# A change to a kernel

A Trainium2 kernel in Tile. Each change is traced through the code before it is run; then its result is given, and at the end why.

## The inputs

From the reference program:

~~~python
D_MODEL = 1024
BATCH = 1
SEQ = 1024
DEPTH = 1
HEAD_DIM = 64
SB_HEADS = 8
SB_WIDTH = SB_HEADS * HEAD_DIM
CONV_GROUPS = 4
CONV_WIDTH_CH = CONV_GROUPS * HEAD_DIM
MEM_HEADS = 4
MEM_WIDTH = MEM_HEADS * HEAD_DIM
MIX_WIDTH = SB_WIDTH + CONV_WIDTH_CH + MEM_WIDTH
N_MEM = 256
CONV_K = 3
SB_BLOCK = 128
EPS = 1e-6
SPLIT_POINTS = [
    SB_WIDTH,
    2 * SB_WIDTH,
    3 * SB_WIDTH,
    3 * SB_WIDTH + CONV_WIDTH_CH,
    3 * SB_WIDTH + 2 * CONV_WIDTH_CH,
    3 * SB_WIDTH + 3 * CONV_WIDTH_CH,
    3 * SB_WIDTH + 3 * CONV_WIDTH_CH + MEM_WIDTH,
]
PROJ_WIDTH = 3 * SB_WIDTH + 3 * CONV_WIDTH_CH + MEM_WIDTH + MIX_WIDTH
kernel_name = "hymba_sbattn_shortconv_memxattn"
_first_inputs = setup_inputs
_narrow_inputs = setup_inputs
~~~

The reference program's inputs, by name, type and shape:

~~~text
x: float32 [1, 1024, 1024]
mem: float32 [1, 256, 1024]
g_in: float32 [1, 1024]
w_in: float32 [1, 1024, 3584]
conv_w: float32 [1, 3, 256]
conv_b: float32 [1, 256]
g_mem: float32 [1, 1024]
w_mem_kv: float32 [1, 1024, 512]
g_sb_out: float32 [1, 512]
g_conv_out: float32 [1, 256]
g_mem_out: float32 [1, 256]
w_out: float32 [1, 1024, 1024]
g_final: float32 [1024]
~~~

## The kernel

This version passes the check below.

~~~python
from contextlib import ExitStack
from itertools import chain
import concourse.bass as bass
import concourse.tile as tile
from concourse import mybir
from concourse._compat import with_exitstack
F32 = mybir.dt.float32
F32R = mybir.dt.float32r
BF16 = mybir.dt.bfloat16
AF = mybir.ActivationFunctionType
ALU = mybir.AluOpType
AX = mybir.AxisListType
P = 128
T = 1024
D = 1024
KC = D // P
TB = T // P
NMEM = 256
EPS = 1e-6
QSCALE = 0.125
RATIO = (1.87, 1.87, 1.87, 1.87, 1.66, 1.66, 1.4, 1.4, 1.4, 1.4, 2.5, 2.5)
H = 512
@with_exitstack
def hymba_kernel(ctx, tc, xT, xr, wp, wv, memT, memr, wmem, cols, eye, wout, gfin, out):
    nc = tc.nc
    PSUM = bass.MemoryType.PSUM
    const = ctx.enter_context(tc.tile_pool(name="const", bufs=1))
    xpool = ctx.enter_context(tc.tile_pool(name="xpool", bufs=16))
    wring = ctx.enter_context(tc.tile_pool(name="wring", bufs=2))
    stg = ctx.enter_context(tc.tile_pool(name="stg", bufs=3))
    vyp = ctx.enter_context(tc.tile_pool(name="vyp", bufs=1))
    ps_pj = ctx.enter_context(tc.tile_pool(name="ps_pj", bufs=2, space=PSUM))
    ps_z = ctx.enter_context(tc.tile_pool(name="ps_z", bufs=1, space=PSUM))
    ps_tr = ctx.enter_context(tc.tile_pool(name="ps_tr", bufs=1, space=PSUM))
    ps_av = ctx.enter_context(tc.tile_pool(name="ps_av", bufs=1, space=PSUM))
    uid = [0]
    def nm(s):
        uid[0] += 1
        return f"{s}_{uid[0]}"
    def pj_tile():
        return ps_pj.tile([P, 2 * H], F32, tag="pj", name=nm("pj"))
    def z_tile():
        return ps_z.tile([P, 2 * H], F32, tag="z", name=nm("z"))
    def tr_tile():
        return ps_tr.tile([P, H], F32, tag="tr", name=nm("tr"))
    def av_tile():
        return ps_av.tile([P, H], F32, tag="av", name=nm("av"))
    def stage(shape=None, dt=F32):
        return stg.tile(shape or [P, T], dt, tag="stg", name=nm("stg"))
    def slot(n, shape, dt, name):
        return vyp.tile(shape, dt, tag=f"s{n}", name=nm(name))
    def f(ap):
        return ap.bitcast(F32)
    col = const.tile([P, 32], F32, name="col")
    gin = lambda k: col[:, k : k + 1]
    gmem = lambda k: col[:, 8 + k : 9 + k]
    gout = lambda c: col[:, 16 + c : 17 + c]
    cw = lambda cc, i: col[:, 24 + 3 * cc + i : 25 + 3 * cc + i]
    cb = lambda cc: col[:, 30 + cc : 31 + cc]
    M = const.tile([P, T], BF16, name="mask")
    ident = const.tile([P, P], F32, name="ident")
    nhalf = const.tile([P, 8], F32, name="nhalf")
    nc.vector.memset(nhalf, -0.5)
    ones = const.tile([P, 2], F32R, name="ones")
    onesf = const.tile([P, 2], F32, name="onesf")
    nc.vector.memset(onesf, 1.0)
    nc.vector.tensor_copy(ones, onesf)
    rstd = const.tile([P, TB], F32, name="rstd")
    rq = const.tile([P, TB], F32, name="rq")
    nrq = const.tile([P, TB], F32, name="nrq")
    rb = const.tile([P, T], F32, name="rb")
    rstdm = const.tile([P, 2], F32, name="rstdm")
    rg = const.tile([P, 3, TB], F32, name="rg")
    sums = const.tile([P, TB], F32, name="sums")
    sumsm = const.tile([P, 2], F32, name="sumsm")
    gsum = [const.tile([P, TB], F32, name=f"gsum{g}") for g in range(3)]
    def inv_rms(dst, src, width, n):
        nc.vector.tensor_scalar(dst, src, 1.0 / n, EPS, op0=ALU.mult, op1=ALU.add)
        nc.gpsimd.tensor_tensor(dst, dst, nhalf[:, 0:width], op=ALU.pow)
    def load_w(src, shape):
        hi = wring.tile(shape, F32R, tag="whi", name=nm("whi"))
        lo = wring.tile(shape, F32R, tag="wlo", name=nm("wlo"))
        raw = wring.tile(shape, F32, tag="wraw", name=nm("wraw"), bufs=1)
        nc.sync.dma_start(out=raw, in_=src)
        nc.scalar.copy(hi, raw)
        nc.gpsimd.tensor_tensor(lo, raw, f(hi), op=ALU.subtract)
        return hi, lo
    def row_stats(j):
        xs = xsp.tile([P, T], F32, tag="xs", name=nm("xs"))
        nc.sync.dma_start(out=xs, in_=xr[j])
        nc.scalar.activation(xs, xs, AF.Square, accum_out=sums[:, j : j + 1])
    xh, xl = [], []
    vps = []
    for _ in range(2):
        t = pj_tile()
        vps += [t[:, 0:H], t[:, H : 2 * H]]
    t = z_tile()
    vps += [t[:, 0:H], t[:, H : 2 * H]]
    vps += [tr_tile(), av_tile()]
    nc.sync.dma_start(out=col, in_=cols)
    start = ExitStack()
    xsp = start.enter_context(tc.tile_pool(name="xsp", bufs=6))
    wsp = start.enter_context(tc.tile_pool(name="wsp", bufs=3))
    xrows = []
    for k in range(KC):
        h = xpool.tile([P, T], F32R, tag="X", name=nm("xh"))
        l = xpool.tile([P, T], F32R, tag="X", name=nm("xl"))
        xs = xsp.tile([P, T], F32, tag="xs", name=nm("xs"))
        nc.sync.dma_start(out=xs, in_=xT[k])
        ws, wh, wl = (wsp.tile([P, H], d, tag=t, name=nm(t))
                      for t, d in (("ws", F32), ("wsh", F32R), ("wsl", F32R)))
        nc.sync.dma_start(out=ws, in_=wv[k])
        nc.scalar.copy(wh, ws)
        nc.gpsimd.tensor_tensor(wl, ws, f(wh), op=ALU.subtract)
        nc.scalar.activation(h, xs, AF.Copy, scale=gin(k))
        nc.vector.scalar_tensor_tensor(l, xs, gin(k), f(h), op0=ALU.mult, op1=ALU.subtract)
        xh.append(h)
        xl.append(l)
        passes = [(a, j) for a in range(3) for j in range(TB)]
        if k == KC - 1:
            passes = [(a, j) for j in range(TB) for a in range(3)]
        for a, j in passes:
            xx, ww = ((h, wh), (h, wl), (l, wh))[a]
            nc.tensor.matmul(vps[j], lhsT=xx[:, j * P : (j + 1) * P], rhs=ww,
                             start=(k == 0 and a == 0), stop=(k == KC - 1 and a == 2))
        if k:
            row_stats(k - 1)
    nc.sync.dma_start(out=ident, in_=eye)
    row_stats(KC - 1)
    inv_rms(rstd, sums, TB, D)
    nc.vector.tensor_scalar(rq, rstd, QSCALE, None, op0=ALU.mult)
    nc.vector.tensor_scalar(nrq, rstd, -QSCALE, None, op0=ALU.mult)
    vh = [[None, None] for _ in range(4)]
    for p in range(4):
        for hf in range(2):
            vh[p][hf] = slot(2 * p + hf, [P, 4, 2, P], F32R, "vh")
    for j in range(TB):
        v3 = vps[j].rearrange("p (h d) -> p h d", d=64)
        for p in range(4):
            dst = vh[p][j // 4][:, j % 4]
            src = v3[:, 2 * p : 2 * p + 2, :]
            nc.scalar.activation(dst[:, :, 0:64], src, AF.Copy, scale=rstd[:, j : j + 1])
            nc.vector.scalar_tensor_tensor(dst[:, :, 64:128], src, rstd[:, j : j + 1],
                                           f(dst[:, :, 0:64]), op0=ALU.mult, op1=ALU.subtract)
    rps = z_tile()
    for j in range(TB):
        nc.tensor.matmul(rps[:, j * P : (j + 1) * P],
                         lhsT=rstd[:, j : j + 1].broadcast_to([P, P]), rhs=ident,
                         start=True, stop=True)
    nc.scalar.copy(rb, rps)
    queue = []
    ready = []
    def prefetch():
        if queue:
            src, shape = queue.pop(0)
            ready.append(load_w(src, shape))
    def next_w():
        if not ready:
            prefetch()
        w = ready.pop(0)
        prefetch()
        return w
    def proj():
        wh, wl = next_w()
        ps = pj_tile()
        for k in range(KC):
            for a, (ww, xx) in enumerate(((wh, xh), (wh, xl), (wl, xh))):
                for hf in range(2):
                    nc.tensor.matmul(ps[:, hf * H : (hf + 1) * H], lhsT=ww[:, k, :],
                                     rhs=xx[k][:, hf * H : (hf + 1) * H],
                                     start=(k == 0 and a == 0), stop=(k == KC - 1 and a == 2))
            yield 1.3
        return ps
    start.close()
    nc.vector.memset(M, 0.0)
    nc.vector.tensor_copy(M[:, 1 : P + 1], ident)
    attn = ExitStack()
    qkp = attn.enter_context(tc.tile_pool(name="qkp", bufs=2))
    stack = attn.enter_context(tc.tile_pool(name="stack", bufs=2))
    sgp = attn.enter_context(tc.tile_pool(name="sgp", bufs=2))
    fp = attn.enter_context(tc.tile_pool(name="fp", bufs=2))
    wtp = attn.enter_context(tc.tile_pool(name="wtp", bufs=2))
    small = attn.enter_context(tc.tile_pool(name="small", bufs=4))
    def head_stacks(dst, src, a):
        top, bot = slice(0, 64), slice(64, 128)
        hs, ls = (top, bot) if a == 0 else (bot, top)
        nc.scalar.copy(dst[hs], src[hs])
        nc.vector.tensor_tensor(dst[ls], src[hs], f(dst[hs]), op=ALU.subtract)
    def q_stacks(qf, a):
        q = stack.tile([P, T], F32R, tag="q", name=nm("q"))
        qs = stack.tile([P, T], F32R, tag="qs", name=nm("qs"))
        head_stacks(q, qf, a)
        nc.sync.dma_start(out=f(qs[0:64]), in_=f(q[64:128]))
        nc.sync.dma_start(out=f(qs[64:128]), in_=f(q[0:64]))
        return q, qs
    def evac_rb(ps, dst=None):
        s = stage() if dst is None else dst
        nc.vector.tensor_tensor(s, ps, rb, op=ALU.mult)
        return s
    def transposed(blocks):
        n0 = P if blocks[0] is None else 0
        tr = tr_tile()
        for i, blk in enumerate(blocks):
            if blk is not None:
                nc.tensor.transpose(tr[:, i * P : (i + 1) * P], blk, ident)
        wh = wtp.tile([P, H], F32R, tag="wth", name=nm("wth"))
        wl = wtp.tile([P, H], F32R, tag="wtl", name=nm("wtl"))
        if n0:
            nc.gpsimd.memset(f(wh[:, 0:P]), 0.0)
            nc.gpsimd.memset(f(wl[:, 0:P]), 0.0)
        nc.scalar.copy(wh[:, n0:], tr[:, n0:])
        nc.vector.tensor_tensor(wl[:, n0:], tr[:, n0:], f(wh[:, n0:]), op=ALU.subtract)
        return wh, wl
    def values(av, w2, lhs, first, last):
        for j2 in range(2):
            for a, w in enumerate(w2):
                nc.tensor.matmul(av[:, 0:256], lhsT=lhs[j2], rhs=w[:, 256 * j2 : 256 * j2 + 256],
                                 start=(first and j2 == 0 and a == 0), stop=(last and j2 == 1 and a == 1))
    def put_y(y, av, a, t0):
        own, oth = (slice(0, 64), slice(64, 128)) if a == 0 else (slice(64, 128), slice(0, 64))
        tmp = small.tile([P, 256], F32, tag="avt", name=nm("avt"), bufs=2)
        nc.scalar.copy(tmp[own], av[oth, 0:256])
        for b in range(2):
            c = slice(P - b * P, 2 * P - b * P)
            nc.vector.tensor_tensor(y[own, t0 + b * P : t0 + (b + 1) * P], av[own, c], tmp[own, c],
                                    op=ALU.add)
    def interleave(first, second):
        ta, tb = sum(c for c, _ in first), sum(c for c, _ in second)
        ia = ib = 0
        ca = cb_ = 0.0
        while ia < len(first) or ib < len(second):
            if ib >= len(second) or (ia < len(first) and ca * tb <= cb_ * ta):
                ca += first[ia][0]
                yield first[ia]
                ia += 1
            else:
                cb_ += second[ib][0]
                yield second[ib]
                ib += 1
    def sb_scores(st, sp, b):
        n, j0, i = T - 256 * sp, 256 * sp, 2 * sp + b
        lo = P * b
        z = z_tile()
        m0 = lo if n > 256 else 0
        for s, qq in enumerate((st["q"], st["qs"])):
            for c0, c1 in ((m0, min(n, H)), (H, n)):
                if c1 > c0:
                    nc.tensor.matmul(z[:, c0:c1], lhsT=qq[:, i * P : (i + 1) * P],
                                     rhs=st["k"][:, j0 + c0 : j0 + c1], start=(s == 0), stop=(s == 1))
        F = fp.tile([P, T], F32, tag="F", name=nm("F"))
        sg = sgp.tile([P, T - 256 * (sp % 2)], F32, tag=f"sg{sp % 2}", name=nm("sg"))
        nc.gpsimd.memset(F[:, lo : lo + 1], 0.0)
        nc.scalar.activation(F[:, lo + 1 : n], z[:, lo : n - 1], AF.Sigmoid, scale=nrq[:, i : i + 1])
        nc.scalar.activation(sg[:, lo:n], z[:, lo:n], AF.Sigmoid, scale=rq[:, i : i + 1])
        nc.vector.tensor_tensor_scan(F[:, lo:n], F[:, lo:n], M[:, 0 : n - lo], 0.0, ALU.mult, ALU.max)
        nc.vector.tensor_tensor(sg[:, lo:n], sg[:, lo:n], F[:, lo:n], op=ALU.mult)
        st["sg", sp, b] = sg
    def sb_apply_steps(st, sp, p, a):
        nblk = TB - 2 * sp
        ng = nblk // 2
        def tr_step(g):
            sg0, sg1 = st["sg", sp, 0], st["sg", sp, 1]
            blk = lambda s, jb: s[:, jb * P : (jb + 1) * P]
            j = 2 * g
            st["w", g] = transposed([blk(sg1, j) if g else None, blk(sg0, j), blk(sg1, j + 1), blk(sg0, j + 1)])
        def av_step(g):
            if g == 0:
                st["av"] = av_tile()
            lhs = [vh[p][(2 * sp + 2 * g + j) // 4][:, (2 * sp + 2 * g + j) % 4, a, :] for j in range(2)]
            values(st["av"], st.pop(("w", g)), lhs, g == 0, g == ng - 1)
            if g == ng - 1:
                put_y(ys[p], st["av"], a, 256 * sp)
        steps = [(0.4, lambda: tr_step(0))]
        for g in range(ng):
            if g + 1 < ng:
                steps.append((0.4, lambda g=g: tr_step(g + 1)))
            steps.append((0.45, lambda g=g: av_step(g)))
        return steps
    def stats_prep(y, st):
        s, hi, lo = stage(), stage(dt=F32R), stage(dt=F32R)
        nc.scalar.activation(s, y, AF.Square)
        nc.scalar.copy(hi, s)
        nc.vector.tensor_tensor(lo, s, f(hi), op=ALU.subtract)
        st["sq"] = (hi, lo)
    def stats_sum(st, g, first):
        tr = tr_tile()
        for j in range(TB):
            for b, w in enumerate(st["sq"]):
                nc.tensor.matmul(tr[:, 2 * j : 2 * j + 2], lhsT=w[:, j * P : (j + 1) * P], rhs=ones,
                                 start=(b == 0), stop=(b == 1))
        t2 = tr[:, 0 : 2 * TB].rearrange("p (j two) -> p j two", two=2)[:, :, 0]
        if first:
            nc.vector.tensor_copy(gsum[g], t2)
        else:
            nc.vector.tensor_tensor(gsum[g], gsum[g], t2, op=ALU.add)
    def group_stats(c):
        st = {}
        g = (0, 0, 0, 0, 1, 1, 2, 2)[c]
        def total():
            stats_sum(st, g, c in (0, 4, 6))
            done.add(f"y{c}")
        defer(3.0, lambda: stats_prep(ys[c], st))
        defer(9.0, total)
    clock = [0.0]
    deferred = []
    def defer(dt, fn):
        deferred.append((clock[0] + dt, fn))
    def advance(dt):
        clock[0] += dt
        for item in [d for d in deferred if d[0] <= clock[0]]:
            deferred.remove(item)
            item[1]()
    ys = [None] * 8
    YSLOT = [8, 0, 1, 2, 9, 3, 4, 5]
    def new_y(c):
        ys[c] = slot(YSLOT[c], [P, T], F32, "y")
    def sb_unit(p, a, qk):
        st = {}
        def setup():
            if a == 0:
                new_y(p)
            st["q"], st["qs"] = q_stacks(qk[0], a)
            st["k"] = stack.tile([P, T], F32R, tag="k", name=nm("k"))
            head_stacks(st["k"], qk[1], a)
        stages = [([((T - 256 * sp) / 512 * 0.44, lambda sp=sp, b=b: sb_scores(st, sp, b)) for b in range(2)],
                   sb_apply_steps(st, sp, p, a)) for sp in range(4)]
        return setup, stages, (p if a else None)
    def mem_unit(h, qk, mkv):
        st = {}
        def setup():
            if h % 2 == 0:
                new_y(6 + h // 2)
            st["q"], st["qs"] = q_stacks(qk[h // 2], h % 2)
        def scores(tq):
            z = z_tile()
            for t4 in range(4):
                t = 4 * tq + t4
                for s, qq in enumerate((st["q"], st["qs"])):
                    nc.tensor.matmul(z[:, t4 * NMEM : (t4 + 1) * NMEM], lhsT=qq[:, t * P : (t + 1) * P],
                                     rhs=mkv[0][:, h, :], start=(s == 0), stop=(s == 1))
            z3 = z.rearrange("p (t m) -> p t m", m=NMEM)
            mx = small.tile([P, 4], F32, tag="mx", name=nm("mx"))
            sm = small.tile([P, 4], F32, tag="sm", name=nm("sm"))
            nc.vector.tensor_reduce(mx, z3, axis=AX.X, op=ALU.max)
            nc.vector.tensor_tensor(mx, mx, nrq[:, 4 * tq : 4 * tq + 4], op=ALU.mult)
            e = sgp.tile([P, 4, NMEM], F32, tag="sg0", name=nm("e"))
            for t4 in range(4):
                nc.scalar.activation(e[:, t4], z3[:, t4], AF.Exp, bias=mx[:, t4 : t4 + 1],
                                     scale=rq[:, 4 * tq + t4 : 4 * tq + t4 + 1], accum_out=sm[:, t4 : t4 + 1])
            nc.vector.reciprocal(sm, sm)
            nc.vector.tensor_tensor(e, e, sm.unsqueeze(2).broadcast_to([P, 4, NMEM]), op=ALU.mult)
            st["e", tq] = e
        def tr_step(tq, tp):
            e = st["e", tq]
            blk = lambda mb, b: e[:, 2 * tp + b, mb * P : (mb + 1) * P]
            st["w", tp] = transposed([blk(0, 1), blk(0, 0), blk(1, 1), blk(1, 0)])
        def av_step(tq, tp):
            av = av_tile()
            values(av, st.pop(("w", tp)), [mkv[1][:, mb, h, :] for mb in range(2)], True, True)
            put_y(ys[6 + h // 2], av, h % 2, 512 * tq + 256 * tp)
        stages = [([(0.9, lambda tq=tq: scores(tq))],
                   [(0.4, lambda tq=tq: tr_step(tq, 0)), (0.4, lambda tq=tq: tr_step(tq, 1)),
                    (0.45, lambda tq=tq: av_step(tq, 0)), (0.45, lambda tq=tq: av_step(tq, 1))])
                  for tq in range(2)]
        return setup, stages, (6 + h // 2 if h % 2 else None)
    def qk_proj(kinds, res):
        for kind in kinds:
            ps = yield from proj()
            dst = qkp.tile([P, T], F32, tag="qk", name=nm("qk"))
            if kind == "q":
                nc.scalar.copy(dst, ps)
            else:
                evac_rb(ps, dst)
            res.append(dst)
    def gate(c):
        ps = yield from proj()
        yield from after(f"y{c}")
        y = ys[c]
        gz = evac_rb(ps)
        sg = stage()
        nc.scalar.activation(sg, gz, AF.Sigmoid)
        nc.vector.scalar_tensor_tensor(y, y, gout(c), gz, op0=ALU.mult, op1=ALU.mult)
        nc.gpsimd.tensor_tensor(y, y, sg, op=ALU.mult)
    def after(name):
        while name not in done:
            yield None
    def mark(name):
        done.add(name)
        yield 0.0
    def conv(cc, need=None):
        ps = yield from proj()
        c1 = evac_rb(ps)
        ps = yield from proj()
        if need:
            yield from after(need)
        new_y(4 + cc)
        y = ys[4 + cc]
        cu = stage()
        nc.vector.tensor_tensor(c1, c1, rb, op=ALU.mult)
        nc.vector.tensor_tensor(cu, ps, c1, op=ALU.mult)
        nc.scalar.activation(y, cu, AF.Identity, scale=cw(cc, 2), bias=cb(cc))
        nc.vector.scalar_tensor_tensor(y[:, 0 : T - 1], cu[:, 1:T], cw(cc, 1), y[:, 0 : T - 1],
                                       op0=ALU.mult, op1=ALU.add)
        nc.vector.scalar_tensor_tensor(y[:, 0 : T - 2], cu[:, 2:T], cw(cc, 0), y[:, 0 : T - 2],
                                       op0=ALU.mult, op1=ALU.add)
        ps = yield from proj()
        bb = evac_rb(ps)
        nc.vector.tensor_tensor(y, y, bb, op=ALU.mult)
        group_stats(4 + cc)
    mem_ps = []
    def mem_chunk(k2):
        if k2 == 0:
            for j in range(2):
                xs = stage()
                nc.sync.dma_start(out=xs, in_=memr[j])
                nc.scalar.activation(xs, xs, AF.Square, accum_out=sumsm[:, j : j + 1])
            inv_rms(rstdm, sumsm, 2, D)
            mem_ps.append(pj_tile())
        ps = mem_ps[0]
        ms = stage([P, 2, NMEM])
        nc.sync.dma_start(out=ms, in_=memT[k2])
        mhl = stage([P, 4, NMEM], F32R)
        mh, ml = mhl[:, 0:2], mhl[:, 2:4]
        for kk in range(2):
            k = 2 * k2 + kk
            nc.scalar.activation(mh[:, kk], ms[:, kk], AF.Copy, scale=gmem(k))
            nc.vector.scalar_tensor_tensor(ml[:, kk], ms[:, kk], gmem(k), f(mh[:, kk]),
                                           op0=ALU.mult, op1=ALU.subtract)
        wh, wl = next_w()
        for kk in range(2):
            k = 2 * k2 + kk
            for a, (ww, mm) in enumerate(((wh, mh), (wl, mh), (wh, ml))):
                for m in range(2):
                    nc.tensor.matmul(ps[:, m * H : (m + 1) * H], lhsT=mm[:, kk, m * P : (m + 1) * P],
                                     rhs=ww[:, kk, :], start=(k == 0 and a == 0),
                                     stop=(k == KC - 1 and a == 2))
            yield 1.3
    def mem_kv(res):
        yield from after("a1")
        ps = mem_ps[0]
        mk = slot(2, [P, 4, NMEM], F32R, "mk")
        mv = slot(3, [P, 2, 4, P], F32R, "mv")
        mkf = []
        for m in range(2):
            mkf.append(small.tile([P, NMEM], F32, tag="avt", name=nm("mkf"), bufs=2))
            nc.scalar.activation(mkf[m], ps[:, m * H : m * H + NMEM], AF.Copy, scale=rstdm[:, m : m + 1])
            src = ps[:, m * H + NMEM : (m + 1) * H].rearrange("p (h d) -> p h d", d=64)
            nc.scalar.activation(mv[:, m, :, 0:64], src, AF.Copy, scale=rstdm[:, m : m + 1])
            nc.vector.scalar_tensor_tensor(mv[:, m, :, 64:128], src, rstdm[:, m : m + 1],
                                           f(mv[:, m, :, 0:64]), op0=ALU.mult, op1=ALU.subtract)
        tr = tr_tile()
        for c in range(2):
            for m in range(2):
                nc.tensor.transpose(tr[:, c * NMEM + m * P : c * NMEM + (m + 1) * P],
                                    mkf[m][:, c * P : (c + 1) * P], ident)
            for a in range(2):
                head_stacks(mk[:, 2 * c + a], tr[:, c * NMEM : (c + 1) * NMEM], a)
        res += [mk, mv]
    done = set()
    def attention(units):
        flat = []
        for n, (need, (setup, stages, last)) in enumerate(units):
            for i, (sc, ap) in enumerate(stages):
                flat.append((n, i, sc, ap))
        steps = [(0.0, units[0][0], units[0][1][0])] + [(c, None, fn) for c, fn in flat[0][2]]
        for m, (n, i, sc, ap) in enumerate(flat):
            need, (setup, stages, last) = units[n]
            if n + 1 < len(units) and i == len(stages) // 2:
                steps.append((0.0, units[n + 1][0], units[n + 1][1][0]))
            nxt = flat[m + 1][2] if m + 1 < len(flat) else []
            steps += [(c, None, fn) for c, fn in interleave(nxt, ap)]
            steps[-1] += (RATIO[n],)
            if last is not None and i == len(stages) - 1:
                steps.append((0.0, None, lambda c=last: (done.add(f"a{c}"), group_stats(c))))
        return steps
    def run(steps, bg, ratio):
        debt = 0.0
        for cost, need, fn, *r in steps:
            while debt > 0 or (need and need not in done):
                c = next(bg, None)
                if c is None:
                    assert not (need and need not in done), need
                    debt = 0.0
                    break
                advance(c)
                debt -= c
            fn()
            advance(cost)
            debt += cost * ratio
            ratio = r[0] if r else ratio
        for c in bg:
            advance(c if c is not None else 1e9)
    U = lambda n: (wp[n], [P, KC, P])
    queue += [U(0), U(4)]
    W = [(wmem[n], [P, 2, H]) for n in range(4)]
    queue += [U(n) for n in (1, 5, 12, 8, 10, 2, 6)]
    queue += [W[0], U(16), W[1], U(20), W[2], U(14), W[3], U(15)]
    queue += [U(n) for n in (17, 3, 7, 18, 13, 9, 11, 21, 22, 23, 19)]
    qk0, qk1, qk2, qk3, qm, mkv = [], [], [], [], [], []
    for _ in qk_proj("qk", qk0):
        pass
    bg = chain(
        qk_proj("qk", qk1), mark("qk1"), conv(0), qk_proj("qk", qk2), mark("qk2"),
        mem_chunk(0), gate(0), mem_chunk(1), gate(4), mem_chunk(2), qk_proj("q", qm), mem_chunk(3),
        mem_kv(mkv), qk_proj("q", qm), mark("qm"), gate(1),
        qk_proj("qk", qk3), mark("qk3"), gate(2),
        conv(1, "a7"), gate(5), gate(6), gate(7), gate(3))
    done.add("qk0")
    units = [(f"qk{p}", sb_unit(p, a, (qk0, qk1, qk2)[p])) for p in range(3) for a in range(2)]
    units += [("qm", mem_unit(h, qm, mkv)) for h in range(4)]
    units += [("qk3", sb_unit(3, a, qk3)) for a in range(2)]
    run(attention(units), bg, RATIO[0])
    inv_rms(rg[:, 0], gsum[0], TB, 512)
    inv_rms(rg[:, 1], gsum[1], TB, 256)
    inv_rms(rg[:, 2], gsum[2], TB, 256)
    attn.close()
    post = ctx.enter_context(tc.tile_pool(name="post", bufs=2))
    gf = post.tile([P, D], F32, name="gf", bufs=1)
    nc.sync.dma_start(out=gf, in_=gfin.partition_broadcast(P))
    order = [4, 5, 6, 7, 0, 1, 2, 3]
    woh, wol = [None] * 8, [None] * 8
    for n, c in enumerate(order):
        hi = xpool.tile([P, D], F32R, tag="X", name=nm("woh"))
        lo = xpool.tile([P, D], F32R, tag="X", name=nm("wol"))
        raw = post.tile([P, D], F32, tag="wor", name=nm("wor"), bufs=3)
        nc.sync.dma_start(out=raw, in_=wout[c])
        nc.scalar.copy(hi, raw)
        eng = nc.gpsimd if n % 2 else nc.vector
        eng.tensor_tensor(lo, raw, f(hi), op=ALU.subtract)
        woh[c], wol[c] = hi, lo
    ssf = post.tile([P, TB], F32, name="ssf", bufs=1)
    for j in range(TB):
        acc = post.tile([P, D], F32, tag="acc", name=nm("acc"), bufs=3)
        nc.sync.dma_start(out=acc, in_=xr[j])
        yh = post.tile([P, 8, P], F32R, tag="yh", name=nm("yh"))
        yl = post.tile([P, 8, P], F32R, tag="yl", name=nm("yl"))
        for c in order:
            src = ys[c][:, j * P : (j + 1) * P]
            nc.scalar.copy(yh[:, c], src)
            nc.vector.tensor_tensor(yl[:, c], src, f(yh[:, c]), op=ALU.subtract)
        for g, cs in ((1, (4, 5)), (2, (6, 7)), (0, (0, 1, 2, 3))):
            ps = z_tile() if g == 2 else pj_tile()
            for c in cs:
                for a, (yy, ww) in enumerate(((yh, woh), (yh, wol), (yl, woh))):
                    for hf in range(2):
                        nc.tensor.matmul(ps[:, hf * H : (hf + 1) * H], lhsT=yy[:, c, :],
                                         rhs=ww[c][:, hf * H : (hf + 1) * H],
                                         start=(c == cs[0] and a == 0), stop=(c == cs[-1] and a == 2))
            nc.vector.scalar_tensor_tensor(acc, ps, rg[:, g, j : j + 1], acc, op0=ALU.mult, op1=ALU.add)
        junk = post.tile([P, D], F32, tag="junk", name=nm("junk"))
        nc.scalar.activation(junk, acc, AF.Square, accum_out=ssf[:, j : j + 1])
        inv_rms(ssf[:, j : j + 1], ssf[:, j : j + 1], 1, D)
        nc.vector.scalar_tensor_tensor(acc, acc, ssf[:, j : j + 1], gf, op0=ALU.mult, op1=ALU.mult)
        nc.sync.dma_start(out=out[j], in_=acc)
def kernel(**inputs):
    import numpy as np
    import concourse.bacc as bacc
    from concourse.bass_utils import run_bass_kernel_spmd
    a = {k: np.asarray(v) for k, v in inputs.items()}
    x = a["x"][0][::-1]
    mem = a["mem"][0]
    w_in = a["w_in"][0]
    starts = list(range(0, 1024, 128)) + list(range(1536, 3584, 128))
    w_tiles = [w_in[:, s : s + 128].reshape(KC, P, P).transpose(1, 0, 2) for s in starts]
    def column(v):
        return np.asarray(v).reshape(-1, P).T
    conv_w = a["conv_w"][0]
    cols = np.concatenate(
        [column(a["g_in"][0]), column(a["g_mem"][0]), column(a["g_sb_out"][0]),
         column(a["g_conv_out"][0]), column(a["g_mem_out"][0])]
        + [conv_w[:, c * P : (c + 1) * P].T for c in range(2)]
        + [column(a["conv_b"][0])], axis=1)
    arrays = {
        "xT": x.T.reshape(KC, P, T),
        "xr": x.reshape(TB, P, D),
        "wp": np.stack(w_tiles),
        "wv": w_in[:, 1024:1536].reshape(KC, P, H),
        "memT": mem.T.reshape(KC // 2, 2, P, NMEM).transpose(0, 2, 1, 3),
        "memr": mem.reshape(2, P, D),
        "wmem": a["w_mem_kv"][0].reshape(KC // 2, 2, P, H).transpose(0, 2, 1, 3),
        "cols": cols,
        "eye": np.eye(P, dtype=np.float32),
        "wout": a["w_out"][0].reshape(KC, P, D),
        "gfin": a["g_final"],
    }
    arrays = {f"in_{k}": np.ascontiguousarray(v) for k, v in arrays.items()}
    nc = bacc.Bacc("TRN2", target_bir_lowering=False, num_devices=1)
    args = [nc.dram_tensor(k, v.shape, mybir.dt.from_np(v.dtype), kind="ExternalInput").ap()
            for k, v in arrays.items()]
    args.append(nc.dram_tensor("out", (TB, P, D), F32, kind="ExternalOutput").ap())
    with tile.TileContext(nc) as tc:
        hymba_kernel(tc, *args)
    r = run_bass_kernel_spmd(nc, [arrays], core_ids=[0])
    got = r.results[0]["out"].reshape(T, D)
    return np.ascontiguousarray(got[::-1])[None]
~~~

## The check

Each version is built for the chip and then run in the instruction-level simulator with its race detector on. The run must end, and the outputs must be finite and agree with the reference within bounds. A version can fail by a data race, a semaphore race, a deadlock, NaN or inf, wrong values, a read of memory that it has not written, or a refusal by the build. The simulator fills memory that was never written with NaN and refuses most reads of bytes that still belong to an earlier tile. Tile gives a tile its slot at its first write; tiles of one tag take their slots in the order in which the code first writes them, while other ready work may be reordered; a deadlock over slots is found when the kernel is built.

## Change 1, to the kernel above

~~~diff
--- before.py
+++ after.py
@@ -18,6 +18,8 @@
 NMEM = 256
 EPS = 1e-6
 QSCALE = 0.125
+PJ_BUFS = 3
+TR_BUFS = 2
 RATIO = (1.87, 1.87, 1.87, 1.87, 1.66, 1.66, 1.4, 1.4, 1.4, 1.4, 2.5, 2.5)
 H = 512
 @with_exitstack
@@ -29,16 +31,16 @@
     wring = ctx.enter_context(tc.tile_pool(name="wring", bufs=2))
     stg = ctx.enter_context(tc.tile_pool(name="stg", bufs=3))
     vyp = ctx.enter_context(tc.tile_pool(name="vyp", bufs=1))
-    ps_pj = ctx.enter_context(tc.tile_pool(name="ps_pj", bufs=2, space=PSUM))
+    ps_pj = ctx.enter_context(tc.tile_pool(name="ps_pj", bufs=PJ_BUFS, space=PSUM))
     ps_z = ctx.enter_context(tc.tile_pool(name="ps_z", bufs=1, space=PSUM))
-    ps_tr = ctx.enter_context(tc.tile_pool(name="ps_tr", bufs=1, space=PSUM))
+    ps_tr = ctx.enter_context(tc.tile_pool(name="ps_tr", bufs=TR_BUFS, space=PSUM))
     ps_av = ctx.enter_context(tc.tile_pool(name="ps_av", bufs=1, space=PSUM))
     uid = [0]
     def nm(s):
         uid[0] += 1
         return f"{s}_{uid[0]}"
     def pj_tile():
-        return ps_pj.tile([P, 2 * H], F32, tag="pj", name=nm("pj"))
+        return ps_pj.tile([P, H], F32, tag="pj", name=nm("pj"))
     def z_tile():
         return ps_z.tile([P, 2 * H], F32, tag="z", name=nm("z"))
     def tr_tile():
@@ -90,13 +92,10 @@
         nc.sync.dma_start(out=xs, in_=xr[j])
         nc.scalar.activation(xs, xs, AF.Square, accum_out=sums[:, j : j + 1])
     xh, xl = [], []
-    vps = []
-    for _ in range(2):
-        t = pj_tile()
-        vps += [t[:, 0:H], t[:, H : 2 * H]]
+    vps = [pj_tile() for _ in range(PJ_BUFS)]
     t = z_tile()
     vps += [t[:, 0:H], t[:, H : 2 * H]]
-    vps += [tr_tile(), av_tile()]
+    vps += [tr_tile() for _ in range(TR_BUFS)] + [av_tile()]
     nc.sync.dma_start(out=col, in_=cols)
     start = ExitStack()
     xsp = start.enter_context(tc.tile_pool(name="xsp", bufs=6))
@@ -105,15 +104,21 @@
     for k in range(KC):
         h = xpool.tile([P, T], F32R, tag="X", name=nm("xh"))
         l = xpool.tile([P, T], F32R, tag="X", name=nm("xl"))
-        xs = xsp.tile([P, T], F32, tag="xs", name=nm("xs"))
-        nc.sync.dma_start(out=xs, in_=xT[k])
         ws, wh, wl = (wsp.tile([P, H], d, tag=t, name=nm(t))
                       for t, d in (("ws", F32), ("wsh", F32R), ("wsl", F32R)))
+        xs = xsp.tile([P, T], F32, tag="xs", name=nm("xs"))
+        parts = [slice(c, c + T // 4) for c in range(0, T, T // 4)] if k == 0 else [slice(0, T)]
+        nc.sync.dma_start(out=xs[:, parts[0]], in_=xT[k][:, parts[0]])
         nc.sync.dma_start(out=ws, in_=wv[k])
-        nc.scalar.copy(wh, ws)
-        nc.gpsimd.tensor_tensor(wl, ws, f(wh), op=ALU.subtract)
-        nc.scalar.activation(h, xs, AF.Copy, scale=gin(k))
-        nc.vector.scalar_tensor_tensor(l, xs, gin(k), f(h), op0=ALU.mult, op1=ALU.subtract)
+        for c in parts[1:]:
+            nc.sync.dma_start(out=xs[:, c], in_=xT[k][:, c])
+        for n, c in enumerate(parts):
+            nc.scalar.activation(h[:, c], xs[:, c], AF.Copy, scale=gin(k))
+            if n == 0:
+                nc.scalar.copy(wh, ws)
+                nc.gpsimd.tensor_tensor(wl, ws, f(wh), op=ALU.subtract)
+            nc.vector.scalar_tensor_tensor(l[:, c], xs[:, c], gin(k), f(h[:, c]),
+                                           op0=ALU.mult, op1=ALU.subtract)
         xh.append(h)
         xl.append(l)
         passes = [(a, j) for a in range(3) for j in range(TB)]
@@ -160,17 +165,18 @@
         w = ready.pop(0)
         prefetch()
         return w
-    def proj():
+    HALVES = (slice(0, H), slice(H, 2 * H))
+    def proj(evac):
         wh, wl = next_w()
-        ps = pj_tile()
-        for k in range(KC):
-            for a, (ww, xx) in enumerate(((wh, xh), (wh, xl), (wl, xh))):
-                for hf in range(2):
-                    nc.tensor.matmul(ps[:, hf * H : (hf + 1) * H], lhsT=ww[:, k, :],
-                                     rhs=xx[k][:, hf * H : (hf + 1) * H],
+        for hf in HALVES:
+            ps = pj_tile()
+            for k in range(KC):
+                for a, (ww, xx) in enumerate(((wh, xh), (wh, xl), (wl, xh))):
+                    nc.tensor.matmul(ps, lhsT=ww[:, k, :], rhs=xx[k][:, hf],
                                      start=(k == 0 and a == 0), stop=(k == KC - 1 and a == 2))
-            yield 1.3
-        return ps
+                if k % 2:
+                    yield 1.3
+            evac(ps, hf)
     start.close()
     nc.vector.memset(M, 0.0)
     nc.vector.tensor_copy(M[:, 1 : P + 1], ident)
@@ -193,10 +199,8 @@
         nc.sync.dma_start(out=f(qs[0:64]), in_=f(q[64:128]))
         nc.sync.dma_start(out=f(qs[64:128]), in_=f(q[0:64]))
         return q, qs
-    def evac_rb(ps, dst=None):
-        s = stage() if dst is None else dst
-        nc.vector.tensor_tensor(s, ps, rb, op=ALU.mult)
-        return s
+    def evac_rb(dst):
+        return lambda ps, hf: nc.vector.tensor_tensor(dst[:, hf], ps, rb[:, hf], op=ALU.mult)
     def transposed(blocks):
         n0 = P if blocks[0] is None else 0
         tr = tr_tile()
@@ -277,17 +281,20 @@
             steps.append((0.45, lambda g=g: av_step(g)))
         return steps
     def stats_prep(y, st):
-        s, hi, lo = stage(), stage(dt=F32R), stage(dt=F32R)
+        s = stage()
         nc.scalar.activation(s, y, AF.Square)
-        nc.scalar.copy(hi, s)
-        nc.vector.tensor_tensor(lo, s, f(hi), op=ALU.subtract)
-        st["sq"] = (hi, lo)
+        st["sq"] = []
+        for hf in HALVES:
+            hl = stage([P, 2, H], F32R)
+            nc.scalar.copy(hl[:, 0], s[:, hf])
+            nc.vector.tensor_tensor(hl[:, 1], s[:, hf], f(hl[:, 0]), op=ALU.subtract)
+            st["sq"].append(hl)
     def stats_sum(st, g, first):
         tr = tr_tile()
         for j in range(TB):
-            for b, w in enumerate(st["sq"]):
-                nc.tensor.matmul(tr[:, 2 * j : 2 * j + 2], lhsT=w[:, j * P : (j + 1) * P], rhs=ones,
-                                 start=(b == 0), stop=(b == 1))
+            for b in range(2):
+                nc.tensor.matmul(tr[:, 2 * j : 2 * j + 2], lhsT=st["sq"][j // 4][:, b, j % 4 * P : (j % 4 + 1) * P],
+                                 rhs=ones, start=(b == 0), stop=(b == 1))
         t2 = tr[:, 0 : 2 * TB].rearrange("p (j two) -> p j two", two=2)[:, :, 0]
         if first:
             nc.vector.tensor_copy(gsum[g], t2)
@@ -299,8 +306,8 @@
         def total():
             stats_sum(st, g, c in (0, 4, 6))
             done.add(f"y{c}")
-        defer(3.0, lambda: stats_prep(ys[c], st))
-        defer(9.0, total)
+        defer(6.0, lambda: stats_prep(ys[c], st))
+        defer(12.0, total)
     clock = [0.0]
     deferred = []
     def defer(dt, fn):
@@ -365,22 +372,21 @@
         return setup, stages, (6 + h // 2 if h % 2 else None)
     def qk_proj(kinds, res):
         for kind in kinds:
-            ps = yield from proj()
             dst = qkp.tile([P, T], F32, tag="qk", name=nm("qk"))
             if kind == "q":
-                nc.scalar.copy(dst, ps)
+                yield from proj(lambda ps, hf: nc.scalar.copy(dst[:, hf], ps))
             else:
-                evac_rb(ps, dst)
+                yield from proj(evac_rb(dst))
             res.append(dst)
     def gate(c):
-        ps = yield from proj()
+        gz = stage()
+        yield from proj(evac_rb(gz))
+        sg = stage()
+        nc.scalar.activation(sg, gz, AF.Sigmoid)
+        nc.gpsimd.tensor_tensor(gz, gz, sg, op=ALU.mult)
         yield from after(f"y{c}")
         y = ys[c]
-        gz = evac_rb(ps)
-        sg = stage()
-        nc.scalar.activation(sg, gz, AF.Sigmoid)
         nc.vector.scalar_tensor_tensor(y, y, gout(c), gz, op0=ALU.mult, op1=ALU.mult)
-        nc.gpsimd.tensor_tensor(y, y, sg, op=ALU.mult)
     def after(name):
         while name not in done:
             yield None
@@ -388,24 +394,24 @@
         done.add(name)
         yield 0.0
     def conv(cc, need=None):
-        ps = yield from proj()
-        c1 = evac_rb(ps)
-        ps = yield from proj()
+        c1, cu = stage(), stage()
+        def evac_u(ps, hf):
+            nc.vector.tensor_tensor(cu[:, hf], ps, c1[:, hf], op=ALU.mult)
+        yield from proj(evac_rb(c1))
+        nc.gpsimd.tensor_tensor(c1, c1, rb, op=ALU.mult)
+        yield from proj(evac_u)
         if need:
             yield from after(need)
         new_y(4 + cc)
         y = ys[4 + cc]
-        cu = stage()
-        nc.vector.tensor_tensor(c1, c1, rb, op=ALU.mult)
-        nc.vector.tensor_tensor(cu, ps, c1, op=ALU.mult)
         nc.scalar.activation(y, cu, AF.Identity, scale=cw(cc, 2), bias=cb(cc))
         nc.vector.scalar_tensor_tensor(y[:, 0 : T - 1], cu[:, 1:T], cw(cc, 1), y[:, 0 : T - 1],
                                        op0=ALU.mult, op1=ALU.add)
         nc.vector.scalar_tensor_tensor(y[:, 0 : T - 2], cu[:, 2:T], cw(cc, 0), y[:, 0 : T - 2],
                                        op0=ALU.mult, op1=ALU.add)
-        ps = yield from proj()
-        bb = evac_rb(ps)
-        nc.vector.tensor_tensor(y, y, bb, op=ALU.mult)
+        bb = stage()
+        yield from proj(evac_rb(bb))
+        nc.gpsimd.tensor_tensor(y, y, bb, op=ALU.mult)
         group_stats(4 + cc)
     mem_ps = []
     def mem_chunk(k2):
@@ -415,8 +421,7 @@
                 nc.sync.dma_start(out=xs, in_=memr[j])
                 nc.scalar.activation(xs, xs, AF.Square, accum_out=sumsm[:, j : j + 1])
             inv_rms(rstdm, sumsm, 2, D)
-            mem_ps.append(pj_tile())
-        ps = mem_ps[0]
+            mem_ps.extend([pj_tile(), pj_tile()])
         ms = stage([P, 2, NMEM])
         nc.sync.dma_start(out=ms, in_=memT[k2])
         mhl = stage([P, 4, NMEM], F32R)
@@ -431,20 +436,19 @@
             k = 2 * k2 + kk
             for a, (ww, mm) in enumerate(((wh, mh), (wl, mh), (wh, ml))):
                 for m in range(2):
-                    nc.tensor.matmul(ps[:, m * H : (m + 1) * H], lhsT=mm[:, kk, m * P : (m + 1) * P],
+                    nc.tensor.matmul(mem_ps[m], lhsT=mm[:, kk, m * P : (m + 1) * P],
                                      rhs=ww[:, kk, :], start=(k == 0 and a == 0),
                                      stop=(k == KC - 1 and a == 2))
             yield 1.3
     def mem_kv(res):
         yield from after("a1")
-        ps = mem_ps[0]
         mk = slot(2, [P, 4, NMEM], F32R, "mk")
         mv = slot(3, [P, 2, 4, P], F32R, "mv")
         mkf = []
         for m in range(2):
             mkf.append(small.tile([P, NMEM], F32, tag="avt", name=nm("mkf"), bufs=2))
-            nc.scalar.activation(mkf[m], ps[:, m * H : m * H + NMEM], AF.Copy, scale=rstdm[:, m : m + 1])
-            src = ps[:, m * H + NMEM : (m + 1) * H].rearrange("p (h d) -> p h d", d=64)
+            nc.scalar.activation(mkf[m], mem_ps[m][:, 0:NMEM], AF.Copy, scale=rstdm[:, m : m + 1])
+            src = mem_ps[m][:, NMEM:H].rearrange("p (h d) -> p h d", d=64)
             nc.scalar.activation(mv[:, m, :, 0:64], src, AF.Copy, scale=rstdm[:, m : m + 1])
             nc.vector.scalar_tensor_tensor(mv[:, m, :, 64:128], src, rstdm[:, m : m + 1],
                                            f(mv[:, m, :, 0:64]), op0=ALU.mult, op1=ALU.subtract)
@@ -528,7 +532,8 @@
         eng = nc.gpsimd if n % 2 else nc.vector
         eng.tensor_tensor(lo, raw, f(hi), op=ALU.subtract)
         woh[c], wol[c] = hi, lo
-    ssf = post.tile([P, TB], F32, name="ssf", bufs=1)
+    nc.vector.tensor_scalar(gf, gf, float(D) ** 0.5, None, op0=ALU.mult)
+    ssf = post.tile([P, TB, 3], F32, name="ssf", bufs=1)
     for j in range(TB):
         acc = post.tile([P, D], F32, tag="acc", name=nm("acc"), bufs=3)
         nc.sync.dma_start(out=acc, in_=xr[j])
@@ -538,20 +543,31 @@
             src = ys[c][:, j * P : (j + 1) * P]
             nc.scalar.copy(yh[:, c], src)
             nc.vector.tensor_tensor(yl[:, c], src, f(yh[:, c]), op=ALU.subtract)
-        for g, cs in ((1, (4, 5)), (2, (6, 7)), (0, (0, 1, 2, 3))):
-            ps = z_tile() if g == 2 else pj_tile()
+        zt = z_tile()
+        groups = [(1, (4, 5), [pj_tile(), pj_tile()]), (2, (6, 7), [zt[:, hf] for hf in HALVES]),
+                  (0, (0, 1, 2, 3), [tr_tile(), tr_tile()])]
+        todo = [(g, hf) for g in range(3) for hf in range(2)]
+        if j == TB - 1:
+            todo = [(0, 0), (0, 1), (1, 0), (1, 1), (2, 0), (2, 1)]
+        for n, hf in todo:
+            g, cs, ps = groups[n]
             for c in cs:
                 for a, (yy, ww) in enumerate(((yh, woh), (yh, wol), (yl, woh))):
-                    for hf in range(2):
-                        nc.tensor.matmul(ps[:, hf * H : (hf + 1) * H], lhsT=yy[:, c, :],
-                                         rhs=ww[c][:, hf * H : (hf + 1) * H],
-                                         start=(c == cs[0] and a == 0), stop=(c == cs[-1] and a == 2))
-            nc.vector.scalar_tensor_tensor(acc, ps, rg[:, g, j : j + 1], acc, op0=ALU.mult, op1=ALU.add)
+                    nc.tensor.matmul(ps[hf], lhsT=yy[:, c, :], rhs=ww[c][:, HALVES[hf]],
+                                     start=(c == cs[0] and a == 0), stop=(c == cs[-1] and a == 2))
+            nc.vector.scalar_tensor_tensor(acc[:, HALVES[hf]], ps[hf], rg[:, g, j : j + 1],
+                                           acc[:, HALVES[hf]], op0=ALU.mult, op1=ALU.add)
         junk = post.tile([P, D], F32, tag="junk", name=nm("junk"))
-        nc.scalar.activation(junk, acc, AF.Square, accum_out=ssf[:, j : j + 1])
-        inv_rms(ssf[:, j : j + 1], ssf[:, j : j + 1], 1, D)
-        nc.vector.scalar_tensor_tensor(acc, acc, ssf[:, j : j + 1], gf, op0=ALU.mult, op1=ALU.mult)
-        nc.sync.dma_start(out=out[j], in_=acc)
+        sj = ssf[:, j]
+        for n, hf in enumerate(HALVES):
+            nc.scalar.activation(junk[:, hf], acc[:, hf], AF.Square, accum_out=sj[:, n : n + 1])
+        nc.vector.scalar_tensor_tensor(sj[:, 2:3], sj[:, 0:1], D * EPS, sj[:, 1:2],
+                                       op0=ALU.add, op1=ALU.add)
+        nc.gpsimd.tensor_tensor(sj[:, 2:3], sj[:, 2:3], nhalf[:, 0:1], op=ALU.pow)
+        for hf in HALVES:
+            nc.vector.scalar_tensor_tensor(acc[:, hf], acc[:, hf], sj[:, 2:3], gf[:, hf],
+                                           op0=ALU.mult, op1=ALU.mult)
+            nc.sync.dma_start(out=out[j][:, hf], in_=acc[:, hf])
 def kernel(**inputs):
     import numpy as np
     import concourse.bacc as bacc
~~~

### Trace

1. Hunks in order.
- `PJ_BUFS = 3`, `TR_BUFS = 2`; the pj tile shrinks to `[P, H]`.
- `vps` is rebuilt from 3 pj, 2 halves of z, 2 tr and 1 av.
- Startup: `xs` for k=0 loads in four column parts; `h` and `l` are made per part.
- `proj(evac)`: two halves, one pj tile each, evacuation after each half.
- `evac_rb` returns a closure.
- `stats_prep`: tag `stg`, now one `[P, T]` tile plus two `[P, 2, H]` tiles. `stats_sum` re-indexes them. Defers become 6.0 and 12.0.
- `qk_proj`, `gate`, `conv`: destination tiles are written half by half, across yields.
- `mem_ps` becomes two pj tiles.
- Tail: gf is scaled, `ssf` is `[P, TB, 3]`, groups use pj, z and tr halves, output is stored in halves.

2. PSUM: pj 3×1 bank, z 1×2, tr 2×1, av 1 make 8 banks of 2 KiB, which the Trainium skill's PSUM page gives as the whole memory. `vps` has 3+2+2+1 = 8 entries for TB = 8. Each start/stop group of `vps` has a whole bank. This closes.

3. Startup parts: `range(0, 1024, 256)` gives four slices covering 0..1023. The last part of `h` and `l` is written before j=6,7 reads it; `wh` and `wl` are written at n=0, before any matmul. Closes.

4. Does holding both mem tiles starve pj? `mem_ps.extend([pj_tile(), pj_tile()])` holds two slots until `mem_kv`. The third serves each half in turn, and each evacuation frees it. `mem_kv` needs only a1 and no new pj tile. Closes on `evac(ps, hf)`.

5. Statistics indexing: j=0 reads `sq[0][:, b, 0:128]`, j=3 reads 384:512, j=4 reads `sq[1]` at 0:128, j=7 at 384:512. Closes.

6. The tag `stg` has `bufs=3`. `stats_prep` needs s together with each of hl0 and hl1: hl1 is made from `s[:, hf]`, so s stays live through hl1's making, and hl0 stays live until the matmuls of `stats_sum` that read it. Question: can another stg tile be live whose release depends on a still later stg tile? In `conv`, c1 is first written by the first-half evacuation of projection 1. It is last read by `evac_u`, which writes cu, also tag `stg`. So a `stats_prep` between c1's first write and cu's first write is the dangerous window.

7. Yield counts of bg, each 1.3: qk1 16, conv(0) to 40, qk2 56, mem0 58, gate0 66, mem1 68, gate4 76, mem2 78, qm 86, mem3 88, qm 96, gate1 104, qk3 120, gate2 128, then conv(1): projection 1 is 129..136, projection 2 is 137..144. The call after yield 132 resumes, evacuates half 0 and first writes c1. The call after yield 140 first writes cu. The window is thus calls 133 to 141.

8. Foreground costs. One sb unit: scores 1.76+1.32+0.88+0.44 = 4.4, apply 3.4+2.55+1.7+0.85 = 8.5, total 12.9. The next unit's first scores are interleaved early.
- End of unit 1: cost 27.56, debt 51.5, yield 40. `group_stats(0)` is at clock 79.56; its prep is due at 85.56 and conv(0)'s about 0.66 later, both inside qk2, where no stage tile is held by bg. The second prep waits for the first `stats_sum`, whose matmuls need no stg slot. Closes.
- End of unit 3: cost 53.36, debt 99.8, yield 77. The prep falls about 3.9 of bg later, in qm's projection. Closes.
- End of unit 5: cost 78.30, debt 142.17, yield 110. The prep falls in qk3. Closes.

9. End of unit 7: cost 88.70, debt 157.41, yield 122, clock 247.30; prep due 253.30. Steps by hand from debt -1.19: 0.9 (clock 248.2), yield 123, 0.4, 0.4, 0.45, yield 124 (252.05), 0.45 (252.5), then 0.9 takes the clock to 253.4 and fires the prep. Gate2's gz is first written on the call for yield 125. So gz comes after hl1 and takes the slot of s. sg waits for `stats_sum`, which needs no stg slot. This one closes narrowly.

10. End of unit 9: its last stage interleaves 1.76 of scores instead of 0.9, so cost 99.96 and debt 157.41 + 11.26×1.4 = 173.17. Bg stands at yield 134 (174.2), clock 274.16. c1 was already first written, on call 133. `defer(6.0, ...)` makes the prep of y7 due at 280.16. Even if all of the interval were bg time, five yields would cover it and reach only 139, before cu's first write on call 141. At ratio 1.4 it falls near yield 137. The prep is inside the window either way.

11. Slot order of `stg` there: c1, s(7), hl0(7), hl1(7), cu. Earlier holders do free: gz and sg of gate2 end at its multiply on call 129, and the y6 pair ends at its `stats_sum`, due at 259.3. Then:
- c1 holds slot one until `nc.vector.tensor_tensor(cu[:, hf], ps, c1[:, hf], op=ALU.mult)` has run for both halves;
- s holds slot two until `nc.vector.tensor_tensor(hl[:, 1], s[:, hf], ...)` of the second hl;
- hl0 holds slot three until `stats_sum` reads it;
- hl1 needs a fourth slot. s waits on hl1. c1 waits on cu, which comes after hl1 in first-write order. hl0's release needs the j=0..3 matmuls of `stats_sum`.

12. Question on hl0: could `stats_sum`'s j=0..3 matmuls run without hl1, and so free it? They read only `sq[0]`, and `other ready work may be reordered`, so they are not waiting on hl1 by data. They write the y7 tr tile, and its slot depends on earlier tr tiles. That tile is due 6.0 later in clock, after unit 10's first transposes. These need sg tiles, score tiles and av tiles, none from `stg`; unit 10's values use vh. If the j=0..3 matmuls go ahead, hl0 frees, hl1 takes its slot, and the ring moves. This corrects step 11: the cycle is not closed by hl0 on data alone. It closes only if the release of hl0 also waits on something behind hl1, such as the scheduler not passing the blocked ops.

13. Does anything on that path wait on hl1? y7's `stats_sum` is due at clock 286.16. Projection 2 of conv(1) is emitted around it; its first half's pj tile is evacuated by `evac_u` into cu, behind hl1, but three pj slots exist and the mem pair is free by then. The transposes and tr slots are independent of pj. The printed lines show no wait, so an escape exists if matmuls j=0..3 may pass. Whether they may pass rests on the ready-work rule, which permits it for instructions that are ready.

14. Tail: `(sum0 + D*EPS) + sum1` to the power -0.5, times `sqrt(D)` in gf, equals the old factor. Groups use pj 2, z 2 and tr 2 banks with `TR_BUFS` = 2; each half has a start and a stop. `gate`'s reordered product keeps its factors, and gpsimd touches only SBUF. Closes.

15. Weighing: values, banks and first reads close. The one serious place is the y7 prep inside conv(1): c1, s and hl0 fill the three stg slots while hl1 and cu queue. The only way out is an early half of a later `stats_sum`, and it needs much reordering past blocked scalar and vector work. A slot deadlock found at the build is forecast, with a pass possible through that escape.

Verdict before the run: it deadlocks (chance of passing: 42 in 100).

### Result

The version passed the check.

## Why change 1 passed

A near version deadlocked:

~~~text
DeadlockException: Deadlock detected!
Tile stg_783_3972 (needed by I-3975, InstTensorTensor from kernel.py::287) is waiting for a slot of tag 'stg' of pool 'stg' (bufs=3); all of that tag's slots are held by stg_730_3750, stg_781_3970, stg_782_3971.
Tile wraw_875_4456 (needed by I-4457, InstDMACopy from kernel.py::86) is waiting for a slot of tag 'wraw' of pool 'wring' (bufs=1); all of that tag's slots are held by wraw_845_4296.
Tile whi_843_4294 (needed by I-4298, InstTensorCopy from kernel.py::87) is waiting for a slot of tag 'whi' of pool 'wring' (bufs=2); all of that tag's slots are held by whi_777_3957, whi_811_4134.
[cut]
~~~

From that version to this one:

~~~diff
--- before.py
+++ after.py
@@ -282,15 +282,18 @@
         return steps
     def stats_prep(y, st):
-        s, hi, lo = stage(), stage(dt=F32R), stage(dt=F32R)
+        s = stage()
         nc.scalar.activation(s, y, AF.Square)
-        nc.scalar.copy(hi, s)
-        nc.vector.tensor_tensor(lo, s, f(hi), op=ALU.subtract)
-        st["sq"] = (hi, lo)
+        st["sq"] = []
+        for hf in HALVES:
+            hl = stage([P, 2, H], F32R)
+            nc.scalar.copy(hl[:, 0], s[:, hf])
+            nc.vector.tensor_tensor(hl[:, 1], s[:, hf], f(hl[:, 0]), op=ALU.subtract)
+            st["sq"].append(hl)
     def stats_sum(st, g, first):
         tr = tr_tile()
         for j in range(TB):
-            for b, w in enumerate(st["sq"]):
-                nc.tensor.matmul(tr[:, 2 * j : 2 * j + 2], lhsT=w[:, j * P : (j + 1) * P], rhs=ones,
-                                 start=(b == 0), stop=(b == 1))
+            for b in range(2):
+                nc.tensor.matmul(tr[:, 2 * j : 2 * j + 2], lhsT=st["sq"][j // 4][:, b, j % 4 * P : (j % 4 + 1) * P],
+                                 rhs=ones, start=(b == 0), stop=(b == 1))
         t2 = tr[:, 0 : 2 * TB].rearrange("p (j two) -> p j two", two=2)[:, :, 0]
         if first:
~~~

The place most likely to break is the y7 `stats_prep` that falls between the first writes of c1 and cu in `conv(1, "a7")`. The three `stg` slots then hold c1, s and the first piece. c1 is released only after `nc.vector.tensor_tensor(cu[:, hf], ps, c1[:, hf], op=ALU.mult)`, and cu queues behind the last piece.

In the near version, `lo` reads both s and hi, so neither can be released first. Its message fits this: stg_783, needed by I-3975, an InstTensorTensor at line 287, waits while stg_730, stg_781 and stg_782 hold the slots. By the header of the second diff, line 287 is the `lo` subtraction. Names are numbered in the order of the tile() calls, so stg_781, stg_782 and stg_783 are s, hi and `lo`. The remaining holder, stg_730, is c1 by the order of first writes. The wraw and whi waits are likely downstream.

The passing version fills each `hl` completely in its own loop trip, and the sum reads `st["sq"][j // 4]`. The matmuls for j = 0 to 3 need only hl0. They write a tr tile, whose slots do not depend on `stg`. They run, hl0 releases, hl1 takes its slot, s releases, and cu takes that one.

The deciding rule comes from the stated check: slots follow first-write order within a tag, while other ready work may be reordered. The message fits the first half, and the pass fits the second.

On a chip. No chip run of this version is shown, and a pass in the simulator leaves that open.

The trace in hindsight. Step 15 went wrong. Steps 12 and 13 had already found that the j = 0 to 3 matmuls "read only `sq[0]`" and that "The printed lines show no wait". Step 15 then forecast a deadlock because the escape "needs much reordering past blocked scalar and vector work". That assumed a limit on reordering which no printed rule gives. The check states that other ready work may be reordered, and these matmuls write a tr tile with no dependence on `stg`. Steps 6 and 15 were also wrong to treat conv(1) as the only such window: gz in `gate` is released only after a multiply that reads the later tile sg. By the same count unit 11 ends at yield 176, so the y3 prep fires after yield 181, between the first write of gate(3)'s gz on call 181 and that of its sg, and it has the same way out through hl0.

Step 11 set down "s waits on hl1. c1 waits on cu" next to hl0 as if it were a ring. Step 12 rightly corrected it: a ring needs all three holders stuck, and hl0 is not. The test was printed: list the readers of hl0, `hl[:, 1]` of its own trip and half of `stats_sum`, and neither touches hl1.

The count in step 10, c1 first written on call 133 and cu on call 141, recounts correctly. It agrees with the near message showing an extra holder beside s and hi.

To carry over. When a change splits staging tiles in a pool whose slots can all be held, list every reader and writer of each holder. If one holder's readers and writers need no later tile of that tag and are otherwise ready, its slot passes to the next tile, even when they are written later in the code; then ask the same of the holders that result, until no tile of the tag is left waiting.
